# A change to a kernel

A Trainium2 kernel in raw Bass. Each change is traced through the code before it is run; then its result is given, and at the end why.

## The inputs

From the reference program:

~~~python
D_MODEL = 1024
BATCH = 1
SEQ = 512
DEPTH = 2
N_A_LAYERS = DEPTH // 2
N_B_LAYERS = DEPTH - N_A_LAYERS
EPS = 1e-6
CHUNK = 128
A_WIDTH = 2 * D_MODEL
A_GROUP_WIDTH = 256
A_GROUPS = A_WIDTH // A_GROUP_WIDTH
HEAD_DIM = 128
DILATED_GROUPS = ((128, 1), (512, 4), (2048, 16))
N_GROUPS = len(DILATED_GROUPS)
Q_HEADS_PER_GROUP = D_MODEL // HEAD_DIM
KV_HEADS_PER_GROUP = 2
Q_PER_KV = Q_HEADS_PER_GROUP // KV_HEADS_PER_GROUP
N_Q_HEADS = N_GROUPS * Q_HEADS_PER_GROUP
N_KV_HEADS = N_GROUPS * KV_HEADS_PER_GROUP
B_WIDTH = Q_HEADS_PER_GROUP * HEAD_DIM
BAND = 128
DEPTH_2 = 1
HEAD_DIM_2 = 64
FOX_HEADS = 8
DIFF_HEADS = 4
FOX_WIDTH = FOX_HEADS * HEAD_DIM_2
DIFF_WIDTH = DIFF_HEADS * 2 * HEAD_DIM_2
MIX_WIDTH = FOX_WIDTH + DIFF_WIDTH
IN_WIDTH = 3 * FOX_WIDTH + FOX_HEADS + 3 * DIFF_WIDTH
D_FF = ((8 * D_MODEL // 3 + 255) // 256) * 256
BLOCK_Q = 128
_drawn_inputs = setup_inputs
def setup_inputs(seed=0):
    out = dict(first_inputs(seed))
    for name, value in second_inputs(seed + 1).items():
        if name != "x":
            out[name + "_2"] = value
    return out
def setup_inputs(seed=0):
    import zlib
    import numpy as np
    out = dict(_drawn_inputs(seed))
    spreads = {}
    factors = {'a_ada_b': 8.0,
     'a_norm_g': 4.894,
     'a_sgu_g': 8.0,
     'a_b_spatial': 8.0,
     'kv_ada_b': 8.0,
     'kv_norm_g': 8.0,
     'k_norm_g': 8.0,
     'b_ada_b': 8.0,
     'b_norm_g': 8.0,
     'b_q_norm_g': 8.0,
     'ln1_g_2': 42.424,
     'ln2_g_2': 42.761,
     'b_f_2': 192.487,
     'fox_qk_g_2': 59.235,
     'diff_qk_g_2': 64.0,
     'diff_lam_2': 3.196,
     'diff_norm_g_2': 200.0}
    for name, (base, spread) in spreads.items():
        noise = np.random.default_rng([zlib.crc32(name.encode()), seed]).standard_normal(out[name].shape)
        drawn = base * np.exp(spread * noise) if base else spread * noise
        out[name] = __import__('jax').numpy.asarray(drawn.astype(out[name].dtype))
    for name, factor in factors.items():
        out[name] = (out[name] * factor).astype(out[name].dtype)
    return out
~~~

## The kernel

This version passes the check below. Parts that the changes do not touch are left out, as marked.

~~~python
import math
import numpy as np
import concourse.bass as bass
from concourse import mybir
from concourse.alu_op_type import AluOpType as ALU
F32 = mybir.dt.float32
F32R = mybir.dt.float32r
ACT = mybir.ActivationFunctionType
AX = mybir.AxisListType.X
P = 128
TOK = 512
TB = TOK // P
DM = 1024
KT = DM // P
# ... lines 15 to 17 left out
GROUPS = 8
QH = DM // P
# ... lines 20 to 26 left out
W_V = 0
W_UZ = W_V + 8
# ... lines 29 to 31 left out
W_OUTB = W_B + 16
W_Q2 = W_OUTB + 4
# ... lines 34 to 56 left out
def constants():
# ... lines 58 to 61 left out
    place = 4 * (n % 32) + n // 32
    apart = place[:, None] - place[None, :]
    d4 = 4 * (i - j)
# ... lines 65 to 71 stand in the diff
    slopes = np.broadcast_to(-np.array(SLOPES_B, np.float32), (P, 24))
    tiles = [ident, causal_t, np.where(d >= 0, d, FAR), np.where(i >= j, 0.0, -FAR), slopes]
    return [np.concatenate(part, axis=1).astype(np.float32) for part in (tiles, blocks)]
# ... lines 75 to 77 left out
NCONST = K_SLOPE + 24
def program(nc, d):
    base = 16512
# ... lines 81 to 99 stand in the diff
    consts = at("consts", [P, NCONST], take(4 * NCONST))
# ... lines 101 to 129 stand in the diff
    sq = [at(f"sq{s}", [P, TOK], T[s]) for s in range(2)]
    sq_first = [at(f"sq_first{s}", [P, TOK], off_h + 2 * KB * s) for s in range(8)]
    c_in = at("c_in", [1, DM], off_h + 16 * KB)
    one_row = at("one_row", [1, P], off_h + 24 * KB)
    idle = at("idle", [P, TOK], T[7], F32R)
    sq_a = [at("sq_a0", [P, TOK], T[2]), at("sq_a1", [P, TOK], T[6])]
    y0 = at("y0", [P, TOK], T[3])
    y0_half = at("y0_half", [P, TOK], T[4])
    sq_sum = at("sq_sum", [P, TOK], T[5])
# ... lines 139 to 145 stand in the diff
    ada_up = [at(f"ada_up{s}", [P, 2, DM], big + 8 * KB * s) for s in range(UP)]
    ada_v = [at(f"ada_v{s}", [P, DM], big + 32 * KB + 4 * KB * s) for s in range(4)]
    x_n = at("x_n", [P, KT, TOK], big + 48 * KB)
    h_full = at("h_full", [P, KT, TOK], big + 48 * KB)
    csil = [at("csil0", [P, DM], big + 68 * KB), at("csil1", [P, DM], T[0])]
    ws_t = at("ws_t", [P, GROUPS, P], big + 64 * KB)
    ada_out = [at(f"ada_out{s}", [P, DM], off) for s, off in enumerate((off_ada, off_ada + 4 * KB, big + 64 * KB, big + 68 * KB))]
    b_sp = at("b_sp", [P, GROUPS, P], off_blocks)
    gelu_u = [at(f"gelu_u{s}", [P, TOK], T[2 + s]) for s in range(2)]
    tanh_z = at("tanh_z", [P, TOK], T[4])
    mixed = [at(f"mixed{s}", [P, TOK], T[5 + s]) for s in range(2)]
    v_stage = [at(f"v_stage{s}", [P, TB, P], T[7 + s]) for s in range(2)]
# ... lines 158 to 182 stand in the diff
    m_lo = at("m_lo", [P, KT, TOK], big + 40 * KB, F32R)
# ... lines 184 to 196 stand in the diff
    gate_min = at("gate_min", [8, TOK], T[7])
    gate_log = at("gate_log", [8, TOK], T[7])
# ... lines 199 to 208 stand in the diff
    gu = [at(f"gu{s}", [P, TOK], T[4 + s]) for s in range(2)]
    G = [nc.alloc_psum_tensor(f"acc{n}", [P, TOK], F32) for n in range(4)]
    T0 = nc.alloc_psum_tensor("turn0", [P, TOK], F32)
    T1 = nc.alloc_psum_tensor("turn1", [P, TOK], F32)
    NB = nc.alloc_psum_tensor("norm", [P, TOK], F32)
    AD = nc.alloc_psum_tensor("ada", [P, TOK], F32)
    FIRST_KV = (G[2], G[3], T0, T1)
    FIRST_V = ((G[0], T0, G[1], T1), (G[2], AD, G[3], NB))
    def sem(name):
        return nc.alloc_semaphore(name)
    vecs_loaded, ones_ready, consts_loaded, ws_loaded = sem("vecs_loaded"), sem("ones_ready"), sem("consts_loaded"), sem("ws_loaded")
    x_loaded = [sem("x_loaded0"), sem("x_loaded1")]
    small_loaded, blocks_loaded, stored = sem("small_loaded"), sem("blocks_loaded"), sem("stored")
# ... lines 222 to 230 left out
    hi_done, lo_done = sem("hi_done"), sem("lo_done")
# ... lines 232 to 241 left out
    bias_done, bias_ready, pre_normed = sem("bias_done"), sem("bias_ready"), sem("pre_normed")
    v_sums_done, v_stat_dve, v_stat_act = sem("v_sums_done"), sem("v_stat_dve"), sem("v_stat_act")
    v_staged, mix_done, mix_freed = sem("v_staged"), sem("mix_done"), sem("mix_freed")
# ... lines 245 to 251 stand in the diff
    head_out, ybhi_done, yblo_done = sem("head_out"), sem("ybhi_done"), sem("yblo_done")
    wf_zeroed, wfhi_done, wflo_done, fg_done = sem("wf_zeroed"), sem("wfhi_done"), sem("wflo_done"), sem("fg_done")
    fgate_act, fgate_dve, c_turned, c_col_ready = sem("fgate_act"), sem("fgate_dve"), sem("c_turned"), sem("c_col_ready")
# ... lines 255 to 264 left out
        return N_2 + (8, 13, 18, 19)[a]
    UNITS2 = [(kind, qb) for qb in range(TB) for kind in (2, 0, 1)]
# ... lines 267 to 272 stand in the diff
        return tile.rearrange("p (i r) -> p r i", r=4)
    def four(tile):
# ... lines 275 to 278 left out
    TURNS += [[(c, lo) for c in pair for lo in (2 * P, 3 * P)] for pair in ((0, 1), (2, 3))]
    def s_reads(u):
        before = sum(2 if kind == 2 else 1 for kind, qb in UNITS2[:u])
        return before, before % 2
    block = nc.Block()
    with block:
        @block.sync
        def _(sp):
            weights, ada_weights = d["weights"], d["ada"]
            def load(u, par, used=2048):
# ... lines 289 to 291 left out
                sp.dma_start(w_raw[par][:, 0:used], src).then_inc(w_loaded[par], 16)
# ... lines 293 to 350 left out
            sp.dma_start(bf_col[:, :], d["b_f_2"].rearrange("a h -> h a")).then_inc(small_loaded, 16)
            sp.dma_start(wf_raw[:, :, :], d["forget"]).then_inc(small_loaded, 16)
            sp.dma_start(b_sp[:, :, :], d["a_b_spatial"][0].rearrange("g t -> (g t)").partition_broadcast(P)
                         .rearrange("p (g t) -> p g t", g=GROUPS)).then_inc(small_loaded, 16)
# ... lines 355 to 396 left out
        def _(pool):
            def stage(j, par):
                ge(pool, mix_done, j - 1)
                nc.gpsimd.tensor_tensor(v_stage[par][:, :, :], v[:, :, bass.ds(j * P, P)],
                                        v_stat[:, 5, :].unsqueeze(2).broadcast_to([P, TB, P]), ALU.mult).then_inc(v_staged, 1)
# ... lines 402 to 422 left out
            stage(1, 1)
            with pool.Fori(1, AT // 2) as i:
# ... lines 425 to 430 stand in the diff
            sum_squares(2, sq_sum[:, :], lambda m: sq[m % 2][:, :])
            sum_squares(3, sq_sum[:, :], lambda m: sq[m % 2][:, :])
        @block.scalar
        def _(act):
            eps_col = eps_tile[:, :]
            def to_hi(u, par, used=2048):
# ... lines 437 to 443 stand in the diff
                nc.scalar.activation(y0[:, :], total, ACT.Ln, scale=1.0 / count, bias=eps_col).then_inc(ln_done, 1)
                act.wait_ge(ln_done, k + 1)
# ... lines 446 to 450 left out
            def square(src, hi, full, bias=0.0):
# ... lines 452 to 459 left out
            def x_round(i, m, dilate=False):
                act.wait_ge(gs_done, (1, 3, 4)[i])
                if dilate:
                    nc.scalar.activation(four(h_hi[:, m, :]), dilated(x[:, m, :]), ACT.Identity, scale=gscale[:, m:m + 1]).then_inc(xghi_done, 1)
                else:
                    nc.scalar.activation(xg_hi[:, m, :], x[:, m, :], ACT.Identity, scale=gscale[:, m:m + 1]).then_inc(xghi_done, 1)
# ... lines 466 to 478 left out
            for kt in range(KT):
# ... lines 480 to 486 left out
                nc.scalar.activation(h_hi[:, kt, :], h_full[:, kt, :], ACT.Copy).then_inc(hhi_done, 1)
            def v_chunk(u, par, first=False):
                n = 2 * u + par - W_V
                for hb in range(2):
# ... lines 491 to 501 left out
                    for t in range(2 * hb, 2 * hb + 2):
                        act_v = nc.scalar.activation(v_sq[:, t, :], v[:, t, bass.ds(256 * n, 256)], ACT.Square,
                                                     accum_out=v_sums[:, t, bass.ds(n, 1)])
# ... lines 505 to 508 left out
            act.wait_ge(c2_loaded, 16)
            nc.scalar.activation(csil[1][:, :], csil[1][:, :], ACT.Silu).then_inc(csil_ready, 1)
# ... lines 511 to 517 stand in the diff
            act.preload_act_table_set("natural_log_exp_and_others")
            act.wait_ge(v_stat_dve, 1)
            nc.scalar.activation(v_stat[:, 1, :], v_stat[:, 0, :], ACT.Ln, scale=1.0 / AW, bias=eps_col).then_inc(v_stat_act, 1)
            act.wait_ge(v_stat_act, 1)
            nc.scalar.activation(v_stat[:, 2, :], v_stat[:, 1, :], ACT.Exp, scale=-0.5).then_inc(v_stat_act, 1)
            act.wait_ge(v_stat_act, 2)
            nc.scalar.activation(v_stat[:, 3, :], v_stat[:, 2, :], ACT.Square, scale=math.sqrt(0.5 / AW)).then_inc(v_stat_act, 1)
            act.wait_ge(lam_part, 2)
            nc.scalar.activation(lam_two[:, :], lam_two[:, :], ACT.Exp).then_inc(lam_exp, 1)
            def uz_pair(u):
                j = 2 * u - W_UZ
                for par in range(2):
# ... lines 530 to 537 left out
                    nc.scalar.activation(y_hi[:, j + par, :], mixed[par][:, :], ACT.Copy).then_inc(yhi_done, 1)
# ... lines 539 to 543 left out
            act.dma_start(blocks[:, :], d["blocks"]).then_inc(blocks_loaded, 16)
# ... lines 545 to 577 left out
            def head(n, p, mho, attend, project):
# ... lines 579 to 582 left out
                def z_start():
# ... lines 584 to 588 left out
                    nc.scalar.activation(z_b[1 - p][:, :], G[1][:, :], ACT.Copy).then_inc(z_freed, 1)
                def exps(c):
                    act.wait_ge(max_done, 4 * m + c + 1)
                    lo = P if c == 0 else 0
                    nc.scalar.activation(s_b[c][:, lo:256], s_b[c][:, lo:256], ACT.Exp, bias=row_stat[:, 0, 0, c:c + 1],
                                         accum_out=row_stat[:, 0, 1, c:c + 1])
                    nc.scalar.activation(s_b[c][:, 256:TOK], s_b[c][:, 256:TOK], ACT.Exp, bias=row_stat[:, 0, 0, 4 + c:5 + c],
                                         accum_out=row_stat[:, 0, 1, 4 + c:5 + c]).then_inc(exp_done, 1)
                def joint_exp():
                    act.wait_ge(far_ready, m + 1)
                    nc.scalar.activation(row_part[:, :, :], row_far[:, :, :], ACT.Exp).then_inc(far_exp, 1)
                def turn_copy(m, c):
# ... lines 601 to 603 left out
                    nc.scalar.activation(p_t[c % 2][:, 0:width], (T0, T1)[c % 2][:, 0:width], ACT.Copy).then_inc(pt_act, 1)
# ... lines 605 to 639 left out
            def out_round(n, p, mho):
                act.wait_ge(head_out, n - 1)
                nc.scalar.activation(yb_hi[:, mho + 4 * p, :], yb[:, :], ACT.Copy).then_inc(ybhi_done, 1)
# ... lines 643 to 666 left out
            act.wait_ge(acc_freed, 2 * W_Q2 - 15)
            square(pre[2], sq_hi_2, sq[0], w_shift[:, 0:1])
            def head_square(mi, bank):
                k = norm2(0, mi)
                act.wait_ge(mm_done, 2 * W_Q2 + mi + 1)
# ... lines 672 to 674 left out
            nc.scalar.activation(gate_abs[:, :], T0[0:8, :], ACT.Abs, bias=bf_col[:, :]).then_inc(fgate_act, 1)
# ... lines 676 to 683 left out
            def turn2_copy(n):
                act.wait_ge(turn2_done, n + 1)
                width = (UNITS2[n % 12][1] + 1) * P
                nc.scalar.activation(pt_2[n % 3][:, 0:width], T0[:, 0:width], ACT.Copy).then_inc(pt2_done, 1)
            def fox_round(a):
                act.wait_ge(pv2_done, 12 * a + 12)
                nc.scalar.activation(m_hi[:, a, :], AD[:, :], ACT.Copy).then_inc(mhi_done, 1)
# ... lines 691 to 695 left out
            def diff_round(a):
                act.wait_ge(rstd_done, norm_d(a) + 1)
                nc.scalar.activation(m_hi[:, 4 + a, :], d_out[:, :], ACT.Copy).then_inc(mhi_done, 1)
            def spread_load():
                act.wait_ge(cum_stored, 16)
                for kind in range(2):
                    rows = cum_dram.rearrange("(a k) t -> k a t", k=2)[kind]
                    act.dma_start(c_rows[kind][:, :, :], rows.partition_broadcast(P)).then_inc(c_row_loaded, 16)
# ... lines 704 to 768 left out
            def gate_up(u, f, par, first):
# ... lines 770 to 783 left out
                nc.scalar.activation(gu_hi[:, f, :], gu[par][:, :], ACT.Copy).then_inc(guhi_done, 1)
# ... lines 785 to 798 left out
        def _(dve):
            def f32(tile):
                return tile.bitcast(F32)
            def stt(out, in0, scalar, in1, op0, op1, **more):
                return nc.vector.scalar_tensor_tensor(out, in0, scalar, in1, op0, op1, **more)
# ... lines 804 to 811 stand in the diff
            def ada_v_units(u, par):
                for e in range(UNITS_V):
# ... lines 814 to 823 left out
            def add_bias(lo, hi):
                dve.wait_ge(ada_done, hi - FIRST_MODS)
                nc.vector.tensor_tensor(mods[:, lo:hi], mods[:, lo:hi], mod_bias[:, lo:hi], ALU.add).then_inc(mods_ready, 1)
            def gain(e, scale, g, have):
                dve.wait_ge(mods_ready, have)
                dve.wait_ge(hx_done, 8 * e)
                stt(gscale[:, :], mods[:, scale:scale + 8], 1.0, vecs[:, g:g + 8], ALU.add, ALU.mult).then_inc(gs_done, 1)
                dve.wait_ge(gs_done, e)
            def rstd_end(k, total, count, rstd=rstd):
# ... lines 833 to 835 left out
                stt(rstd[:, :], y0_half[:, :], 1.5, y0[:, :], ALU.subtract, ALU.mult, reverse0=True).then_inc(rstd_done, 1)
                dve.wait_ge(rstd_done, k + 1)
            def square_rest(n, hi, full, lo):
                dve.wait_ge(qsq_ready, n)
                nc.vector.tensor_tensor(lo[:, :], full[:, :], f32(hi[:, :]), ALU.subtract).then_inc(qlo_ready, 1)
# ... lines 841 to 846 left out
            def scale_last(k, out):
                dve.wait_ge(newton_done, k + 1)
                stt(out, y0_half[:, :], 1.5, out, ALU.subtract, ALU.mult, reverse0=True).then_inc(rstd_done, 1)
# ... lines 850 to 852 left out
            def h_scale(e, kt):
                ge(dve, hlo_done, 8 * e + kt - 1)
                stt(hx[kt % 2][:, :], x[:, kt, :], gscale[:, kt:kt + 1], x_rstd[:, :], ALU.mult, ALU.mult).then_inc(hx_done, 1)
            def x_norm(k, e, first):
                dve.wait_ge(y0_done, k + 1)
                dve.wait_ge(hlo_done, 8 * e - 1)
                stt(hx[0][:, :], x[:, 0, :], gscale[:, 0:1], y0[:, :], ALU.mult, ALU.mult).then_inc(hx_start, 1)
# ... lines 860 to 863 left out
                stt(hx[0][:, :], y0_half[:, :], 1.5, hx[0][:, :], ALU.subtract, ALU.mult, reverse0=True).then_inc(hx_done, 1)
                stt(x_rstd[:, :], y0_half[:, :], 1.5, y0[:, :], ALU.subtract, ALU.mult, reverse0=True).then_inc(rstd_done, 1)
                dve.wait_ge(rstd_done, k + 1)
            def h_rest(e, kt, shift, dilate, h=(h_hi, h_lo)):
                dve.wait_ge(hhi_done, 8 * e + kt + 1)
                src, hi, lo = hx[kt % 2][:, :], f32(h[0][:, kt, :]), h[1][:, kt, :]
                if dilate:
                    src, hi, lo = dilated(src), four(hi), four(lo)
                stt(lo, src, mods[:, shift + kt:shift + kt + 1], hi, ALU.add, ALU.subtract).then_inc(hlo_done, 1)
# ... lines 873 to 879 left out
            def x_rest(i, m, dilate=False):
                dve.wait_ge(xghi_done, 8 * i + m + 1)
                if dilate:
                    src, hi, lo = dilated(x[:, m, :]), four(f32(h_hi[:, m, :])), four(h_lo[:, m, :])
                else:
                    src, hi, lo = x[:, m, :], f32(xg_hi[:, m, :]), xg_lo[m][:, :]
                stt(lo, src, gscale[:, m:m + 1], hi, ALU.mult, ALU.subtract).then_inc(xglo_done, 1)
            def shift_split(i, shift):
                ge(dve, bias_done, i)
                nc.vector.tensor_scalar(sh_pair[:, :, 0:1], mods[:, shift:shift + 8].unsqueeze(2), 1.0, None, ALU.mult).then_inc(shift_ready, 1)
# ... lines 890 to 892 left out
            def shift_sum(i, n):
                dve.wait_ge(bias_done, i + 1)
                sums = AD[:, 0:2 * n].rearrange("p (h e) -> p h e", e=2)
                nc.vector.tensor_reduce(w_shift[:, 0:n], sums, AX, ALU.add).then_inc(bias_ready, 1)
            def rescale(n, acc, mm, dilate=False):
                dve.wait_ge(mm_done, mm)
                out, rows = pre[n][:, :], x_rstd[:, :]
                if dilate:
                    out, acc, rows = four(out), four(acc), dilated(rows)
                return nc.vector.tensor_tensor(out, acc, rows, ALU.mult).then_inc(acc_freed, 1)
            def update_x(m, acc, gate, mm, n, dilate=False):
                dve.wait_ge(mm_done, mm)
# ... lines 905 to 927 left out
            nc.vector.tensor_scalar(gains[:, 5:6], vecs[:, G_DN:G_DN + 1], 1.0 - LAM_INIT, None, ALU.mult).then_inc(gains_ready, 1)
# ... lines 929 to 936 left out
            for kt in range(KT):
                dve.wait_ge(hhi_done, kt + 1)
                nc.vector.tensor_tensor(h_lo[:, kt, :], h_full[:, kt, :], f32(h_hi[:, kt, :]), ALU.subtract).then_inc(hlo_done, 1)
# ... lines 940 to 944 left out
            tri = consts[:, K_TRI:K_TRI + P].unsqueeze(1).broadcast_to([P, GROUPS, P])
            nc.vector.tensor_tensor(ws_t[:, :, :], ws_t[:, :, :], tri, ALU.mult).then_inc(ws_ready, 1)
            dve.wait_ge(small_loaded, 64)
            for n in range(2):
                stt(lam_prod[:, 64 * n:64 * n + 64], lam_rows[:, 128 * n:128 * n + 64], 1.0,
                    lam_rows[:, 128 * n + 64:128 * n + 128], ALU.mult, ALU.mult, accum_out=lam_two[:, n:n + 1]).then_inc(lam_part, 1)
# ... lines 951 to 957 stand in the diff
            dve.wait_ge(v_sums_done, 2 * GROUPS)
            nc.vector.tensor_reduce(v_stat[:, 0, :], v_sums[:, :, :], AX, ALU.add).then_inc(v_stat_dve, 1)
            dve.wait_ge(v_stat_act, 3)
            dve.wait_ge(v_stat_dve, 1)
            stt(v_stat[:, 4, :], v_stat[:, 0, :], AW * EPS, v_stat[:, 3, :], ALU.add, ALU.mult).then_inc(v_stat_dve, 1)
            dve.wait_ge(v_stat_dve, 2)
            stt(v_stat[:, 5, :], v_stat[:, 4, :], 1.5, v_stat[:, 2, :], ALU.subtract, ALU.mult, reverse0=True).then_inc(v_stat_dve, 1)
            dve.wait_ge(lam_exp, 1)
            stt(neg_lam[:, :], lam_two[:, 1:2], -LAM_INIT, lam_two[:, 0:1], ALU.add, ALU.subtract).then_inc(lam_ready, 1)
            def uz_pair(u, cond):
                jj = 2 * u - W_UZ
                g = u - W_UZ // 2
                for par in range(2):
# ... lines 971 to 980 left out
                    stt(mix, (T0, T1)[par][:, :].rearrange("p (c t) -> p c t", c=TB), vecs[:, bass.ds(j + G_SGU, 1)],
                        b_sp[:, bass.ds(g, 1), :].broadcast_to([P, TB, P]), ALU.mult, ALU.add).then_inc(mix_freed, 1)
# ... lines 983 to 986 left out
                    nc.vector.tensor_tensor(y_lo[:, :, bass.ds(j * P, P)], mix,
                                            f32(y_hi[:, j, :]).rearrange("p (c t) -> p c t", c=TB),
                                            ALU.subtract).then_inc(ylo_done, 1)
# ... lines 990 to 1024 left out
            for half in range(2):
                dve.wait_ge(mm_done, 2 * W_KV + 3 + half)
                nc.vector.tensor_copy(v_turn[:, 2 * half, :], FIRST_KV[2 * half][:, 0:256])
                nc.vector.tensor_copy(v_turn[:, 2 * half + 1, :], FIRST_KV[2 * half + 1][:, 0:256]).then_inc(acc_freed, 1)
# ... lines 1029 to 1061 left out
            dve.wait_ge(blocks_loaded, 16)
# ... lines 1063 to 1065 left out
            def head_rest(n, p, mho):
                dve.wait_ge(ybhi_done, n - 1)
                nc.vector.tensor_tensor(yb_lo[:, mho + 4 * p, :], yb[:, :], f32(yb_hi[:, mho + 4 * p, :]), ALU.subtract).then_inc(yblo_done, 1)
            def head(n, p, mh, mho, attend, project):
# ... lines 1070 to 1087 left out
                def logits(c):
# ... lines 1089 to 1094 left out
                    lo = P if c == 0 else 0
# ... lines 1096 to 1107 left out
                def step(i):
# ... lines 1109 to 1132 left out
                def weigh(side, c):
                    lo, hi = (P if c == 0 else 0, 256) if side == 0 else (256, TOK)
# ... lines 1135 to 1310 left out
            def v2_copy(t, half):
                dve.wait_ge(mm_done, 2 * (W_Q2 + 3 * t) + half + 5)
# ... lines 1313 to 1321 left out
            nc.vector.tensor_copy(c_col[:, :, :], T1[:, 0:32].rearrange("p (t h) -> p t h", t=TB)).then_inc(c_col_ready, 1)
# ... lines 1323 to 1327 left out
            for t in range(1, 5):
# ... lines 1329 to 1331 left out
                for u in range(13):
# ... lines 1333 to 1353 left out
                    if project and u in (3, 5, 7, 9):
                        mi = u // 2 - 1
                        kn, tile = norm2(t, mi), qk[t % 2][mi][:, :]
                        scale_first(kn, tile, G[mi % 2][:, :], gains[:, 1 + mi:2 + mi]).then_inc(acc_freed, 1)
# ... lines 1358 to 1388 left out
            def gate_up_first():
# ... lines 1390 to 1395 left out
                nc.vector.tensor_scalar(pre[0][:, :], pre[0][:, :], w_shift[:, 0:1], 0.5, ALU.add, ALU.mult).then_inc(pre_normed, 1)
# ... lines 1397 to 1400 left out
                stt(gu[0][:, :], pre[1][:, :], w_shift[:, 1:2], tanh_g[0][:, :], ALU.add, ALU.mult).then_inc(pre_normed, 1)
                dve.wait_ge(guhi_done, 1)
                nc.vector.tensor_tensor(gu_lo[:, 0, :], gu[0][:, :], f32(gu_hi[:, 0, :]), ALU.subtract).then_inc(gulo_done, 1)
            def gate_up(u, f, par, first):
# ... lines 1405 to 1412 left out
                nc.vector.tensor_tensor(gu_lo[:, f, :], gu[par][:, :], f32(gu_hi[:, f, :]), ALU.subtract).then_inc(gulo_done, 1)
# ... lines 1414 to 1432 left out
        def _(pe):
            def mm(out, lhsT, rhs, start, stop):
                return nc.tensor.matmul(out, lhsT, rhs, start=start, stop=stop)
# ... lines 1436 to 1442 left out
            def columns(out, par, half, kts, hi, lo_kt, pieces=None):
                n = 256 if kts <= KT else P
                wh = w_hi[par][:, 0:kts * n].rearrange("p (k n) -> p k n", k=kts)
                wl = w_lo[par][:, 0:kts * n].rearrange("p (k n) -> p k n", k=kts)
                for kt in pieces or range(kts):
                    a_hi, a_lo = wh[:, kt, P * half:P * half + P], wl[:, kt, P * half:P * half + P]
                    mm(out, a_hi, hi[:, kt, :], kt == 0, False)
                    mm(out, a_hi, lo_kt(kt), False, False)
                    last = mm(out, a_lo, hi[:, kt, :], False, kt == kts - 1)
# ... lines 1452 to 1460 stand in the diff
                pe.wait_ge(lo_done, 2 * u + par - 1)
            def h_ready(e, kt):
                pe.wait_ge(hlo_done, 8 * e + kt + 1)
            def add_squares(k, norm, sq=sq):
                pe.wait_ge(sq_added, 6 * k + 6)
                pe.wait_ge(newton_done, norm)
                mm(NB[:, :], ones, sq_sum[:, :], True, False)
                pe.wait_ge(sq_ready, 8 * k + 8)
                mm(NB[:, :], ones, sq[1][:, :], False, True).then_inc(sum_done, 1)
            def xg_lo_of(m):
                return xg_lo[m][:, :]
            def shift_bias(i, par, halves):
                pe.wait_ge(shift_ready, 2 * i + 2)
                wh = w_hi[par][:, :].rearrange("p (k n) -> p k n", k=KT)
                wl = w_lo[par][:, :].rearrange("p (k n) -> p k n", k=KT)
# ... lines 1476 to 1500 left out
            for n in range(2):
                mm(G[n][:, :], one_row[:, :], c_in[:, TOK * n:TOK * n + TOK], True, True).then_inc(c_spread_in, 1)
# ... lines 1503 to 1522 left out
            for kt in range(KT):
# ... lines 1524 to 1526 left out
                for par in range(2):
                    for t in range(TB):
                        last = mm(FIRST_V[par][t][:, 0:256], h_full[:, kt, P * t:P * t + P], w_first[par][:, kt, :], kt == 0, kt == KT - 1)
# ... lines 1530 to 1537 stand in the diff
                    mm(out, h_hi[:, kt, s], wl[:, kt, 0:n], False, False)
                for kt in range(KT):
                    h_ready(0, kt)
                    last = mm(out, h_lo[:, kt, s], wh[:, kt, 0:n], False, kt == KT - 1)
                return last
            v_pair(1, True)
            with pe.Fori(2, W_UZ // 2) as u:
                v_pair(u)
            def uz_pair(u):
                jj = 2 * u - W_UZ
                for par in range(2):
                    j = jj + par
                    chunk_ready(u, par)
                    if isinstance(u, int):
                        pe.wait_ge(v_gelu_done, 2 * (W_UZ - 2 + par) + 2)
                    else:
                        pe.wait_ge(acc_freed, 2 * j - 2)
                    for half in range(2):
                        columns(G[2 * par + half][:, :], par, half, KT, h_hi, h_lo_of).then_inc(mm_done, 1)
# ... lines 1557 to 1580 left out
            def sum_squares(k, n, lhs, hi, lo):
# ... lines 1582 to 1584 left out
                mm(NB[:, :], lhs[:, :], lo[:, :], False, True).then_inc(sum_done, 1)
            def k_squares(c, half):
                sum_squares(N_K + 2 * c + half, 2 * c + half + 1, ones_r, sq_hi_k[half], sq_lo_k[half])
            for c in range(NKV // 2):
# ... lines 1589 to 1591 left out
                else:
                    chunk_ready(w // 2, 0)
                    for half in range(2):
# ... lines 1595 to 1601 left out
                        columns(G[half][:, :], 0, half, KT, hk_hi, hk_lo_of, range(split_at, KT)).then_inc(mm_done, 1)
                        if (c, half) == (1, 0):
                            k_squares(0, 1)
                if c == 0:
                    chunk_ready(w // 2, 1)
# ... lines 1607 to 1613 stand in the diff
                if c == 1:
                    k_squares(1, 0)
                chunk_ready(w // 2, 1)
# ... lines 1617 to 1623 stand in the diff
            def head(n, p, attend, project, prior):
                m, q = n - 1, 1 - p
# ... lines 1626 to 1660 left out
                def scores(c):
# ... lines 1662 to 1667 left out
                    for b in (c - 1, c):
                        if b >= 0:
                            lo = P * (b - c + 1)
                            mm(bank[:, lo:lo + P], q_n[q][0][:, s], natural(k_t[:, q, :], b), True, True)
# ... lines 1672 to 1681 stand in the diff
                        pe.wait_ge(pt_act, 4 * m + c - 1)
                    for b, (tile, lo) in enumerate(TURNS[c]):
                        turned = nc.tensor.transpose((T0, T1)[c % 2][:, P * b:P * b + P], s_b[tile][:, lo:lo + P], ident)
# ... lines 1685 to 1736 left out
            def early_output(half, kts, heads):
# ... lines 1738 to 1740 left out
                else:
                    pe.wait_ge(z_freed, QH)
# ... lines 1743 to 1754 left out
            def output(w0, hi, lo_kt, lo_made, rest, early, between=None):
                late = tuple(kt for kt in range(KT) if kt not in early)
                for c, kts in ((1, early), *((0, (kt,)) for kt in rest), (1, late), (2, range(KT)), (3, range(KT))):
                    w = w0 + c
                    chunk_ready(*divmod(w, 2))
                    if c == 0:
                        pe.wait_ge(lo_made, KT - len(rest) + rest.index(kts[0]) + 1)
# ... lines 1762 to 1772 left out
            pe.wait_ge(s_freed, 4 * QH)
# ... lines 1774 to 1779 left out
            pe.wait_ge(acc_freed, 2 * W_Q2 - 16)
# ... lines 1781 to 1806 left out
            def values2(n):
# ... lines 1808 to 1814 left out
                if u == 0:
                    pe.wait_ge(acc_freed, 2 * (W_Q2 + 3 * a) - 10)
# ... lines 1817 to 1950 left out
def layout(inputs):
# ... lines 1952 to 1959 left out
    def span(w, lo, n=256):
# ... lines 1961 to 2002 left out
    rows = [src[name].reshape(-1, P) for name in ("a_norm_g", "kv_norm_g", "b_norm_g", "ln1_g_2", "ln2_g_2", "a_sgu_g",
# ... lines 2004 to 2006 left out
    tiles, blocks = constants()
# ... lines 2008 to 2022 left out
~~~

## The check

Each version is built for the chip and then run in the instruction-level simulator with its race detector on. The run must end, and the outputs must be finite and agree with the reference within bounds. A version can fail by a data race, a semaphore race, a deadlock, NaN or inf, wrong values, a read of memory that it has not written, or a refusal by the build. The simulator fills memory that was never written with NaN and refuses most reads of bytes that still belong to an earlier tile.

## Change 1, to the kernel above

~~~diff
--- before.py
+++ after.py
@@ -65,7 +65,7 @@
     blocks = [np.where(apart <= 0, apart + P, FAR), np.where(apart >= 0, apart, FAR)]
     blocks.append(np.where(d4 >= 0, d4, FAR))
     blocks.append(np.where((d4 >= 0) & (d4 % 16 == 0), d4, FAR))
-    blocks += [(i == 32 * e + j % 32) * 1.0 for e in range(4)]
+    blocks.append((i % 32 == j % 32) * 1.0)
     blocks.append((i // 32 == np.arange(4)[None, :]) * 1.0)
     x = np.arange(TOK)[None, :]
     d = i + TOK - P - x
@@ -81,19 +81,36 @@
     top = [base]
     def at(name, shape, off, dt=F32):
         return nc.alloc_sbuf_tensor_at(name, shape, dt, offset=off)
-    def take(nbytes):
+    def take(nbytes, step=64):
         off = top[0]
-        top[0] += (nbytes + 63) // 64 * 64
+        top[0] += (nbytes + step - 1) // step * step
         return off
+    def place(rest):
+        top[0] += (rest - top[0]) % 256
+        return top[0]
     KB = 1024
     x = at("x", [P, KT, TOK], take(16 * KB))
     off_h = take(32 * KB)
     h_hi = at("h_hi", [P, KT, TOK], off_h, F32R)
     h_lo = at("h_lo", [P, KT, TOK], off_h + 16 * KB, F32R)
     w_raw = [at(f"w_raw{s}", [P, 2048], take(8 * KB)) for s in range(2)]
-    off_whi, off_wlo = [take(8 * KB) for s in range(2)], [take(8 * KB) for s in range(2)]
+    off_whi, off_wlo = [0, 0], [0, 0]
+    v_sums, row_far = at("v_sums", [P, TB, GROUPS], take(128)), at("row_far", [P, 2, 8], take(64))
+    off_whi[0] = place(128)
+    take(8 * KB)
+    v_stat, row_part = at("v_stat", [P, 8, TB], take(128)), at("row_part", [P, 2, 8], take(64))
+    off_whi[1] = place(128)
+    take(8 * KB)
+    row_stat, sh_pair = at("row_stat", [P, 2, 2, 8], take(128)), at("sh_pair", [P, KT, 2], take(64), F32R)
+    off_wlo[0] = place(128)
+    take(8 * KB)
+    c_col, stat2 = at("c_col", [P, TB, 8], take(128)), at("stat2", [P, 3, 2, 2], take(64))
+    off_wlo[1] = place(128)
+    take(8 * KB)
     w_hi = [at(f"w_hi{s}", [P, 2048], off_whi[s], F32R) for s in range(2)]
     w_lo = [at(f"w_lo{s}", [P, 2048], off_wlo[s], F32R) for s in range(2)]
+    wv_hi = [at(f"wv_hi{s}", [P, 2048], off_whi[s] - 64, F32R) for s in range(2)]
+    wv_lo = [at(f"wv_lo{s}", [P, 2048], off_wlo[s] - 64, F32R) for s in range(2)]
     w_first = [at("w_first0", [P, KT, 256], off_whi[1]), at("w_first1", [P, KT, 256], off_wlo[1])]
     off_ada = take(8 * KB)
     ada_raw = [at(f"ada_raw{s}", [P, DM], off_ada + 4 * KB * s) for s in range(2)]
@@ -101,29 +118,21 @@
     vecs = at("vecs", [P, NVEC + NMOD], take(4 * (NVEC + NMOD)))
     mod_bias = vecs[:, NVEC:NVEC + NMOD]
     mods = at("mods", [P, NMOD], take(4 * NMOD))
-    gains = at("gains", [P, 8], take(32))
-    gscale = at("gscale", [P, 8], take(32))
+    gains = at("gains", [P, 8], take(32, 32))
+    gscale = at("gscale", [P, 8], take(32, 32))
     off_rstd = take(2 * KB)
     x_rstd = at("x_rstd", [P, TOK], off_rstd)
-    v_sums = at("v_sums", [P, TB, GROUPS], take(128))
-    v_stat = at("v_stat", [P, 8, TB], take(128))
-    row_stat = at("row_stat", [P, 2, 2, 8], take(128))
     row_spread = at("row_spread", [P, 16, 4], take(256))
-    row_far = at("row_far", [P, 2, 8], take(64))
-    row_part = at("row_part", [P, 2, 8], take(64))
-    row_max, row_sum, row_inv, row_weight = [at(f"row_{name}", [P, 8], take(32)) for name in ("max", "sum", "inv", "weight")]
-    stat2 = at("stat2", [P, 3, 2, 2], take(64))
-    lam_inv = at("lam_inv", [P, 2], take(8))
-    lam_two = at("lam_two", [P, 2], take(8))
-    neg_lam = at("neg_lam", [P, 1], take(4))
-    c_col = at("c_col", [P, TB, 8], take(128))
-    sh_pair = at("sh_pair", [P, KT, 2], take(64), F32R)
-    w_shift = at("w_shift", [P, 2], take(8))
-    bf_col = at("bf_col", [8, 1], take(4))
+    row_max, row_sum, row_inv, row_weight = [at(f"row_{name}", [P, 8], take(32, 32)) for name in ("max", "sum", "inv", "weight")]
+    lam_inv = at("lam_inv", [P, 2], take(8, 32))
+    lam_two = at("lam_two", [P, 2], take(8, 32))
+    neg_lam = at("neg_lam", [P, 1], take(4, 32))
+    w_shift = at("w_shift", [P, 2], take(8, 32))
+    bf_col = at("bf_col", [8, 1], take(4, 32))
     wf_raw = at("wf_raw", [P, KT, 8], take(256))
     ones_r = at("ones_r", [P, P], take(4 * P), F32R)
     half_r = at("half_r", [P, P], take(4 * P), F32R)
-    eps_tile = at("eps_tile", [P, 1], take(4))
+    eps_tile = at("eps_tile", [P, 1], take(4, 32))
     ident, ones = consts[:, K_ID:K_ID + P], ones_r[:, :].bitcast(F32)
     tmp0 = take(18 * KB)
     T = [tmp0 + 2 * KB * s for s in range(9)]
@@ -139,7 +148,8 @@
     rstd = at("rstd", [P, TOK], T[6])
     hx = [at(f"hx{s}", [P, TOK], T[7 + s]) for s in range(2)]
     off_blocks = take(4 * (8 * P + 4))
-    big = top[0]
+    big = place(128)
+    keys, mid, up = big + 64, big + 96, big + 96
     v = at("v", [P, TB, AW], big)
     y_lo = at("y_lo", [P, TB, AW], big, F32R)
     y_hi = at("y_hi", [P, AT, TOK], big + 32 * KB, F32R)
@@ -158,25 +168,26 @@
     v_sq = at("v_sq", [P, TB, 256], T[2])
     k_t = at("k_t", [P, NKV, TOK], big)
     v_b = at("v_b", [P, TB, NKV * P], big + 12 * KB)
-    hk_hi = at("hk_hi", [P, KT, TOK], big + 24 * KB, F32R)
-    hk_lo = at("hk_lo", [P, KT, TOK], big + 40 * KB, F32R)
-    yb_hi = at("yb_hi", [P, QH, TOK], big + 24 * KB, F32R)
-    yb_lo = at("yb_lo", [P, QH, TOK], big + 40 * KB, F32R)
-    q_n = [[at(f"q_n{s}_{n}", [P, TOK], (big + 68 * KB, off_rstd, T[1])[n] if s == 0 else big + (56 + 2 * n) * KB) for n in range(3)]
+    hk_hi = at("hk_hi", [P, KT, TOK], keys + 24 * KB, F32R)
+    hk_lo = at("hk_lo", [P, KT, TOK], keys + 40 * KB, F32R)
+    yb_hi = at("yb_hi", [P, QH, TOK], mid + 24 * KB, F32R)
+    yb_lo = at("yb_lo", [P, QH, TOK], mid + 40 * KB, F32R)
+    q_n = [[at(f"q_n{s}_{n}", [P, TOK], (up + 68 * KB, off_rstd, T[1])[n] if s == 0 else up + (56 + 2 * n) * KB) for n in range(3)]
            for s in range(2)]
     v_turn = at("v_turn", [P, TB, 256], off_ada + 4 * KB)
     s_b = [at(f"s_b{c}", [P, TOK], off_ada + 2 * KB * c) for c in range(4)]
-    p_t = [at(f"p_t{c}", [P, TOK], big + (62 + 2 * c) * KB) for c in range(2)]
+    p_t = [at(f"p_t{c}", [P, TOK], up + (62 + 2 * c) * KB) for c in range(2)]
     z_b = [at("z_b0", [P, TOK], T[2]), at("z_b1", [P, TOK], T[5])]
-    sq_hi_k = [at(f"sq_hi_k{s}", [P, TOK], big + (56 + 2 * s) * KB, F32R) for s in range(2)]
-    sq_lo_k = [at(f"sq_lo_k{s}", [P, TOK], big + (60 + 2 * s) * KB, F32R) for s in range(2)]
-    sq_hi_q, sq_lo_q = at("sq_hi_q", [P, TOK], big + 66 * KB, F32R), at("sq_lo_q", [P, TOK], big + 70 * KB, F32R)
+    sq_hi_k = [at(f"sq_hi_k{s}", [P, TOK], up + (56 + 2 * s) * KB, F32R) for s in range(2)]
+    sq_lo_k = [at(f"sq_lo_k{s}", [P, TOK], up + (60 + 2 * s) * KB, F32R) for s in range(2)]
+    sq_hi_q, sq_lo_q = at("sq_hi_q", [P, TOK], up + 66 * KB, F32R), at("sq_lo_q", [P, TOK], up + 70 * KB, F32R)
     z_t = at("z_t", [P, TOK], T[7])
     yb = at("yb", [P, TOK], T[8])
-    blocks = at("blocks", [P, 8 * P + 4], off_blocks)
+    blocks = at("blocks", [P, 5 * P + 4], off_blocks)
     bias_blocks = blocks[:, 0:4 * P]
-    spread = [blocks[:, P * (4 + e):P * (5 + e)] for e in range(4)]
-    own_quarter = blocks[:, 8 * P:8 * P + 4]
+    spread = blocks[:, 4 * P:5 * P]
+    own_quarter = blocks[:, 5 * P:5 * P + 4]
+    row_apart = at("row_apart", [P, 4, 16], off_blocks + 4 * (5 * P + 8))
     qk = [[at(f"qk{s}_{n}", [P, TOK], big + (4 * s + n) * 2 * KB) for n in range(4)] for s in range(2)]
     v_2 = [at(f"v2{s}", [P, TB, 2 * P], big + (16 + 4 * s) * KB) for s in range(2)]
     m_hi = at("m_hi", [P, KT, TOK], big + 24 * KB, F32R)
@@ -184,13 +195,13 @@
     c_rows = [at(f"c_rows{kind}", [P, 4, TOK], big + (24 + 16 * kind) * KB) for kind in range(2)]
     c_row = [c_rows[n % 2][:, n // 2, :] for n in range(8)]
     cum_dram = nc.dram_tensor("cum_rows", (8, TOK), F32, kind="Internal").ap()
-    sq_hi_2, sq_lo_2 = at("sq_hi_2", [P, TOK], T[2], F32R), at("sq_lo_2", [P, TOK], big + 70 * KB, F32R)
-    s_2 = [at(f"s_2{s}", [P, 2, TOK], off) for s, off in enumerate((big + 56 * KB, big + 60 * KB, off_blocks))]
-    pt_2 = [at(f"pt_2{s}", [P, TOK], big + 64 * KB + 2 * KB * s) for s in range(3)]
+    sq_hi_2, sq_lo_2 = at("sq_hi_2", [P, TOK], T[2], F32R), at("sq_lo_2", [P, TOK], up + 70 * KB, F32R)
+    s_2 = [at(f"s_2{s}", [P, 2, TOK], off) for s, off in enumerate((up + 56 * KB, up + 60 * KB, off_blocks))]
+    pt_2 = [at(f"pt_2{s}", [P, TOK], up + 64 * KB + 2 * KB * s) for s in range(3)]
     lam_rows = at("lam_rows", [P, 256], T[8])
     lam_prod = at("lam_prod", [P, 128], T[8] + KB)
-    wf_hi = at("wf_hi", [P, KT, P], big + 56 * KB, F32R)
-    wf_lo = at("wf_lo", [P, KT, P], big + 60 * KB, F32R)
+    wf_hi = at("wf_hi", [P, KT, P], up + 56 * KB, F32R)
+    wf_lo = at("wf_lo", [P, KT, P], up + 60 * KB, F32R)
     gate_abs = at("gate_abs", [8, TOK], T[5])
     gate_exp = at("gate_exp", [8, TOK], T[5])
     gate_ln = at("gate_ln", [8, TOK], T[5])
@@ -199,10 +210,10 @@
     gate_one = at("gate_one", [8, TOK], off_ada + 6 * KB)
     cum = at("cum", [8, TOK], T[8])
     d_out = at("d_out", [P, TOK], T[7])
-    assert big + 72 * KB <= 229344, big
+    assert up + 72 * KB <= 229344, up
     pre = [at(f"pre{s}", [P, TOK], off_ada + 2 * KB * s) for s in range(3)]
     xg_hi = at("xg_hi", [P, KT, TOK], big, F32R)
-    xg_lo = [at(f"xg_lo{m}", [P, TOK], big + (16 + 2 * m if m < 4 else 56 + 2 * m) * KB, F32R) for m in range(KT)]
+    xg_lo = [at(f"xg_lo{m}", [P, TOK], big + (16 + 2 * m) * KB if m < 4 else up + (56 + 2 * m) * KB, F32R) for m in range(KT)]
     gu_hi = at("gu_hi", [P, FF1, TOK], big, F32R)
     gu_lo = at("gu_lo", [P, FF1, TOK], big + 32 * KB, F32R)
     tanh_g = [at(f"tanh_g{s}", [P, TOK], T[2 + s]) for s in range(2)]
@@ -245,7 +256,7 @@
     gelu_done, tanh_done, uz_done = sem("gelu_done"), sem("tanh_done"), sem("uz_done")
     y_done, yhi_done, ylo_done = sem("y_done"), sem("yhi_done"), sem("ylo_done")
     qk_done, s_freed, max_done, exp_done = sem("qk_done"), sem("s_freed"), sem("max_done"), sem("exp_done")
-    spread_done, joint_step, far_ready, far_exp = sem("spread_done"), sem("joint_step"), sem("far_ready"), sem("far_exp")
+    apart_done, spread_done, joint_step, far_ready, far_exp = sem("apart_done"), sem("spread_done"), sem("joint_step"), sem("far_ready"), sem("far_exp")
     p_ready, turn_done, v_placed = sem("p_ready"), sem("turn_done"), sem("v_placed")
     pt_act, pv_done = sem("pt_act"), sem("pv_done")
     z_exp, z_freed, z_part = sem("z_exp"), sem("z_freed"), sem("z_part")
@@ -267,6 +278,11 @@
     def ge(eng, semaphore, value):
         if not isinstance(value, int) or value > 0:
             eng.wait_ge(semaphore, value)
+    V_CHUNKS = (*range(2, 8), *(W_Q2 + 3 * t + 2 for t in range(4)))
+    def weights_at(u, par):
+        if isinstance(u, int) and 2 * u + par in V_CHUNKS:
+            return wv_hi[par], wv_lo[par]
+        return w_hi[par], w_lo[par]
     def next_chunk(u, par):
         return (u, 1) if par == 0 else (u + 1, 0)
     def dilated(tile):
@@ -425,6 +441,14 @@
                 for par in range(2):
                     stage(2 * i + par, par)
             sum_squares(1, sq_sum[:, :], lambda m: sq_a[m % 2][:, :])
+            def quarters(m):
+                pool.wait_ge(exp_done, 4 * m + 4)
+                ge(pool, spread_done, m)
+                stats = row_stat[:, 0, :, :].rearrange("p k n -> p (k n)").unsqueeze(1).broadcast_to([P, 4, 16])
+                nc.gpsimd.tensor_tensor(row_apart[:, :, :], stats, own_quarter.unsqueeze(2).broadcast_to([P, 4, 16]), ALU.mult).then_inc(apart_done, 1)
+            pool.wait_ge(blocks_loaded, 16)
+            for m in range(QH):
+                quarters(m)
             pool.wait_ge(pv_done, 4 * QH)
             nc.gpsimd.memset(wf_hi[:, :, :].bitcast(F32), 0.0).then_inc(wf_zeroed, 1)
             nc.gpsimd.memset(wf_lo[:, :, :].bitcast(F32), 0.0).then_inc(wf_zeroed, 1)
@@ -437,7 +461,7 @@
                 act.wait_ge(w_loaded[par], 16 * u)
                 if not (isinstance(u, int) and 2 * u + par == 2):
                     act.wait_ge(mm_done, 4 * u + 2 * par - 2)
-                nc.scalar.activation(w_hi[par][:, 0:used], w_raw[par][:, 0:used], ACT.Copy).then_inc(hi_done, 1)
+                nc.scalar.activation(weights_at(u, par)[0][:, 0:used], w_raw[par][:, 0:used], ACT.Copy).then_inc(hi_done, 1)
             def rstd_start(k, total, count, whole=False):
                 act.wait_ge(sum_done, k + 1)
                 ge(act, rstd_done if whole else newton_done, k)
@@ -511,7 +535,7 @@
             to_hi(2, 0)
             v_chunk(1, 0)
             v_chunk(1, 1)
-            with act.Fori(2, W_UZ // 2) as u:
+            for u in range(2, W_UZ // 2):
                 for par in range(2):
                     to_hi(*next_chunk(u, par))
                     v_chunk(u, par)
@@ -804,8 +828,8 @@
             def to_lo(u, par, used=2048):
                 dve.wait_ge(hi_done, 2 * u + par - 1)
                 ge(dve, lo_done, 2 * u + par - 2)
-                nc.vector.tensor_tensor(w_lo[par][:, 0:used], w_raw[par][:, 0:used], f32(w_hi[par][:, 0:used]), ALU.subtract)\
-                    .then_inc(lo_done, 1)
+                hi, lo = weights_at(u, par)
+                nc.vector.tensor_tensor(lo[:, 0:used], w_raw[par][:, 0:used], f32(hi[:, 0:used]), ALU.subtract).then_inc(lo_done, 1)
             def unit(k, tile, cond):
                 stt(tile[:, :], tile[:, :], 1.0, csil[cond][:, :], ALU.mult, ALU.mult,
                     accum_out=mods[:, bass.ds(k + FIRST_MODS, 1)]).then_inc(ada_done, 1)
@@ -951,7 +975,7 @@
             to_lo(2, 0)
             ada_v_units(1, 0)
             ada_v_units(1, 1)
-            with dve.Fori(2, W_UZ // 2) as u:
+            for u in range(2, W_UZ // 2):
                 for par in range(2):
                     to_lo(*next_chunk(u, par))
                     ada_v_units(u, par)
@@ -1452,9 +1476,9 @@
                 return last
             def h_lo_of(kt):
                 return h_lo[:, kt, :]
-            def rows(out, par, t, lo, n, pieces=range(KT), h=(h_hi, h_lo)):
-                wh = w_hi[par][:, :].rearrange("p (k n) -> p k n", k=KT)
-                wl = w_lo[par][:, :].rearrange("p (k n) -> p k n", k=KT)
+            def rows(out, par, t, lo, n, pieces=range(KT), h=(h_hi, h_lo), w=(wv_hi, wv_lo)):
+                wh = w[0][par][:, :].rearrange("p (k n) -> p k n", k=KT)
+                wl = w[1][par][:, :].rearrange("p (k n) -> p k n", k=KT)
                 s = slice(P * t, P * t + P)
                 return split(out, lambda kt: (h[0][:, kt, s], h[1][:, kt, s], wh[:, kt, lo:lo + n], wl[:, kt, lo:lo + n]), KT, pieces)
             def chunk_ready(u, par):
@@ -1530,8 +1554,8 @@
                         if kt == KT - 1 and t % 2 == 1:
                             last.then_inc(mm_done, 1)
             def rows_late(out, par, t, n):
-                wh = w_hi[par][:, :].rearrange("p (k n) -> p k n", k=KT)
-                wl = w_lo[par][:, :].rearrange("p (k n) -> p k n", k=KT)
+                wh = wv_hi[par][:, :].rearrange("p (k n) -> p k n", k=KT)
+                wl = wv_lo[par][:, :].rearrange("p (k n) -> p k n", k=KT)
                 s = slice(P * t, P * t + P)
                 for kt in range(KT):
                     mm(out, h_hi[:, kt, s], wh[:, kt, 0:n], kt == 0, False)
@@ -1607,7 +1631,7 @@
                     for kt in range(KT):
                         h_ready(1, kt)
                         for t in range(TB):
-                            last = rows(FIRST_KV[t][:, 0:256], 1, t, 0, 256, (kt,), h=(hk_hi, hk_lo))
+                            last = rows(FIRST_KV[t][:, 0:256], 1, t, 0, 256, (kt,), (hk_hi, hk_lo), (w_hi, w_lo))
                             if kt == KT - 1 and t % 2 == 1:
                                 last.then_inc(mm_done, 1)
                     continue
@@ -1617,7 +1641,7 @@
                 for half in range(2):
                     pe.wait_ge(acc_freed, 2 * w + half - 17)
                     for t in range(2):
-                        last = rows(G[2 + half][:, 256 * t:256 * t + 256], 1, 2 * half + t, 0, 256, h=(hk_hi, hk_lo))
+                        last = rows(G[2 + half][:, 256 * t:256 * t + 256], 1, 2 * half + t, 0, 256, range(KT), (hk_hi, hk_lo), (w_hi, w_lo))
                     last.then_inc(mm_done, 1)
                     if half == 0:
                         k_squares(c, 1)
@@ -1672,10 +1696,8 @@
                     mm(bank[:, 256:384], q_n[q][1][:, s], k_t[:, 2 + q, s], True, True)
                     mm(bank[:, 384:512], q_n[q][2][:, s], k_t[:, 4 + q, s], True, True).then_inc(qk_done, 1)
                 def spread_stats():
-                    pe.wait_ge(exp_done, 4 * m + 4)
-                    for e in range(4):
-                        out = mm(T1[:, 16 * e:16 * e + 16], spread[e], row_stat[:, 0, :, :].rearrange("p k n -> p (k n)"), True, True)
-                    out.then_inc(spread_done, 1)
+                    pe.wait_ge(apart_done, m + 1)
+                    mm(T1[:, 0:64], spread, row_apart[:, :, :].rearrange("p c n -> p (c n)"), True, True).then_inc(spread_done, 1)
                 def turn(c):
                     pe.wait_ge(p_ready, 4 * m + c + 1)
                     if c >= 2:
~~~

### Trace

1. Hunks in order.
- `constants`: four `spread` blocks become one, `i % 32 == j % 32`; `blocks` shrinks to 5·128+4 columns.
- `take` gains `step`; `place` aligns mod 256; small stats go into gaps before `w_hi`/`w_lo`; new `wv_hi`/`wv_lo` lie 64 bytes below them.
- Small tiles packed at 32 bytes.
- `big = place(128)`, `keys`, `mid`, `up`: `hk_*` move +64; those of `yb_*`, `q_n`, `p_t`, `sq_*`, `s_2`, `pt_2`, `wf_*`, `xg_lo[4..7]` that stood on `big` move +96; new `row_apart`.
- New semaphore `apart_done`; `V_CHUNKS`, `weights_at`.
- Pool: `quarters` writes `row_apart`.
- ACT `to_hi` and DVE `to_lo` use `weights_at`; two `Fori` become `range`.
- PE: `rows` defaults to `wv_*`, `rows_late` reads `wv_*`, KV calls pass `w_*`; `spread_stats` is one matmul into `T1[:, 0:64]`.

2. Weight layout. 16512 mod 256 = 128. After `x`, `h`, `w_raw` (64 KiB) top is 82048. `v_sums` 82048–82176, `row_far` 82176–82240; 82240 mod 256 = 64, so `place(128)` gives 82304. `wv_hi[0]` starts at 82240, exactly the end of `row_far`, and ends at 90432, inside `w_hi[0]` (82304–90496). `v_stat` 90496, `row_part` 90624–90688, `off_whi[1]` 90752, `wv_hi[1]` 90688. The pattern repeats: `off_wlo` 99200 and 107648, top 115840. No `wv_*` tile touches a stat tile.

3. Space. `off_ada` 115840, `consts` at 124032. The old layout reached `consts` at 82048+32768+8192 = 123008, so +1024 here. Removed further down: 128·3+64+64+64+128+64 = 768; twelve tiles go from 64 to 32 bytes: −384. Net −128 before `place(128)`, then up to 255 of padding plus 96. `K_SLOPE`, `NVEC`, `NMOD` are left out, so the total cannot be formed; growth is at most about 220 bytes against `assert up + 72 * KB <= 229344`. Starts at multiples of 32 satisfy the element alignment the Trainium skill ("SBUF — State Buffer") requires.

4. Do writer and reader agree on `wv` versus `w`? `V_CHUNKS` holds 2..7 and `W_Q2+2, +5, +8, +11`. ACT: `to_hi(2, 0)` is chunk 4; loop u=2 gives (2,1)=5, (3,0)=6; u=3 gives (3,1)=7, (4,0)=8=`W_UZ`, which goes to `w_hi`. DVE walks the same chunks, with u now an int so `weights_at` resolves. PE `v_pair` runs u=1,2,3, chunks 2..7, through `rows`/`rows_late`, on `wv_*`. `uz_pair` uses `columns` on `w_*` from chunk 8. `v2_copy` waits on `2 * (W_Q2 + 3 * t) + half + 5`, the increments of chunk `W_Q2+3t+2`, matching the list. The `to_hi` calls for those chunks are left out; the DVE loop `for t in range(1, 5)` is a Python loop. The KV calls pass `(w_hi, w_lo)` for chunks outside the list, so both sides match.

5. Are the overlapping names ordered? `to_hi` waits `mm_done >= 4u+2par-2`: chunk 8 waits 14, the end of chunk 6's matmuls on `wv_hi[0]`. `to_lo` follows `hi_done`. The 64-byte shift stays inside the same slot plus its own gap, so this wait covers both names. The skipped wait for chunk 2 concerns par 0, whose `wv_hi[0]` does not overlap `w_first` (`off_whi[1]`, `off_wlo[1]`); chunk 3 waits `mm_done >= 4`, the four `FIRST_V` increments.

6. Spread arithmetic. Old: T1[j, 16e+n] = stat[32e + j%32, n]. New: `row_apart[i, c, n]` = stat[i, n]·(i//32 == c); the matmul sums over i with i%32 == j%32, leaving stat[32c + j%32, n] in column 16c+n. The added terms are products with zero, exact for finite stats. Same 64 columns, one `start=True` matmul, one `spread_done` per head as before.

7. `row_apart` bytes. Offset `off_blocks + 2592`, after `blocks` (2576 bytes), 256 bytes long, within the 4112 taken. It aliases `b_sp` earlier and `s_2[2]` later. Pool writes all [4,16] before the matmul reads. The first write follows `blocks_loaded >= 16` and `exp_done >= 4`; the old `blocks` DMA overwrote all of `b_sp` under the same ordering. Operands are SBUF only, legal for GpSimd.

8. Pool–PE handshake. m=0: Pool waits `exp_done >= 4`, no `spread_done` wait, increments `apart_done` to 1; PE waits 1. m=3: waits 16 and `spread_done >= 3` (matmul 2 finished reading `row_apart`), increments to 4. m=7: 32, 7, then 8. Each semaphore has one producer in order. Is `row_stat` rewritten for head m+1 while Pool reads? Formerly the PE read it and signalled `spread_done`; now that signal follows `apart_done`, so any chain through `spread_done` covers Pool's read. The DVE lines 1087–1135 are left out. The removed `pe.wait_ge(exp_done, 4m+4)` holds transitively for the T1 write. Pool's earlier `sum_squares(1, …)` serves the update before attention, and the `pv_done` wait comes after all heads, so no cycle shows.

9. New overlaps from the shifts. The danger is a shifted tile spilling into an unshifted neighbour.
- `hk_hi` big+24K+64, above `v_b` (ends big+24K). `hk_lo` ends big+56K+64, below `sq_hi_k` at big+56K+96.
- `yb_lo` ends big+56K+96, exactly `q_n[1][0]`. `q_n[1]`, `p_t`, `sq_hi_q`, `q_n[0][0]`, `sq_lo_q` share `up` and stay adjacent.
- `xg_lo[0..3]` occupy big+16K..24K, below `yb_hi`; `xg_lo[4..7]` up+64K..72K.
- Layer 2: `m_lo` ends big+56K; `s_2[0]`, `s_2[1]`, `pt_2`, `wf_*`, `sq_lo_2` all sit on `up`.

10. Cross-phase pairs. `ada_out[2]`, `ada_out[3]` (big+64K..72K) are unshifted. `sq_lo_k[1]` now ends at big+64K+96, 96 bytes into `ada_out[2]`, which it did not touch before. Is that a race? `ada_out` feeds `mods` during the layer A output; `sq_lo_k` is written after K matmuls, which need `gscale` from `mods`, and x after that output. The users of `ada_out` are left out. `wf_lo` spills likewise but is zeroed after `pv_done >= 32`. `xg_lo[4]` at up+64K overlaps `wf_lo` neither before nor now. `m_lo` and `c_rows[1]` start at big+40K, now 96 bytes inside `yb_hi`; `c_rows` load after `cum_stored`, which follows layer 2's forget-gate matmuls and hence the output matmuls that read `yb_*`. `gu_lo` at big+32K, read in the feed-forward, keeps its extent; `xg_lo[4]` starts at big+64K+96, higher than before, so no overlap is added.

11. Weighing. No printed line shows a certain fault. Chunk naming agrees on ACT, DVE and PE; the spread matmul gives the same values. Possible faults rest on unprinted lines: first the `sq_lo_k[1]` spill into `ada_out[2]` (race), then a layer-2 `to_hi` with a register u (stale read), then the space assertion. The riskiest new access is Pool's write of `row_apart`, closed by `ge(pool, spread_done, m)` and `pe.wait_ge(apart_done, m + 1)`. A pass is the forecast.

Verdict before the run: it passes the check (chance of passing: 66 in 100).

### Result

The version passed the check. It also gave the right result on a Trainium2 chip.

## Why change 1 passed

A near version read memory that it had not written, or went out of bounds:

~~~text
RuntimeError: Attempt to read data for sbuf tensor wf_lo_202 (id: 159) accessed memory that's potentially conflicting with
  - xg_lo4_219 (line 83, 
~~~

From that version to this one:

~~~diff
--- before.py
+++ after.py
@@ -214,5 +214,5 @@
     pre = [at(f"pre{s}", [P, TOK], off_ada + 2 * KB * s) for s in range(3)]
     xg_hi = at("xg_hi", [P, KT, TOK], big, F32R)
-    xg_lo = [at(f"xg_lo{m}", [P, TOK], big + (16 + 2 * m if m < 4 else 56 + 2 * m) * KB, F32R) for m in range(KT)]
+    xg_lo = [at(f"xg_lo{m}", [P, TOK], big + (16 + 2 * m) * KB if m < 4 else up + (56 + 2 * m) * KB, F32R) for m in range(KT)]
     gu_hi = at("gu_hi", [P, FF1, TOK], big, F32R)
     gu_lo = at("gu_lo", [P, FF1, TOK], big + 32 * KB, F32R)
~~~

The change shifts a family of tiles from `big` to `up = big + 96`. It holds only if every tile that starts where a shifted one ends, and is alive with it, moves up at least as far. The pair that decided here is `wf_lo` and `xg_lo[4]`.

`wf_lo` is [P, 8, 128] at 4 bytes, 4 KiB from `up + 60 * KB`, so it ends at `up` + 64 KiB. In this version `xg_lo[4]` starts at `up + (56 + 2 * m) * KB` with m = 4, which is `up` + 64 KiB. The tiles touch and share no byte, as in the original kernel, where both stood on `big`.

The near version left `xg_lo[4..7]` at `big + (56 + 2 * m) * KB`. `xg_lo[4]` then started 96 bytes below the end of `wf_lo`, covering the last 24 elements of each partition's `wf_lo` row. Pool zeroes `wf_lo` after `pv_done` reaches `4 * QH`, and `x_rest` writes `xg_lo[m]`. The message names this pair: a read of `wf_lo_202` conflicting with `xg_lo4_219`. The reader is likely the forget-gate matmul; its lines are left out.

The rule comes from the check and the message: for most reads, bytes read under one tile's name must not belong to another tile at that read. On a chip those 96 bytes would likely hold `xg_lo[4]` data (not run).

The trace in hindsight. Step 10 held the deciding check: `xg_lo[4]` at up+64K overlaps `wf_lo` "neither before nor now", resting on the offsets of step 9. The trace gave it one clause and named `row_apart` as the riskiest access instead.

Steps 3, 4, 8 and 10 rested partly on left-out lines. The result settles them for this run: the space assertion holds, the layer-2 chunks find matching `wv_*` or `w_*` names, and `row_stat` is not rewritten under Pool's read. The 96-byte spill of `sq_lo_k[1]` into `ada_out[2]` stands in the passing version and raised no race.

To carry over. When a change moves a group of hand-placed SBUF tiles by a small offset, list every tile that was adjacent to a moved one, including those whose offset sits inside a conditional expression. Recompute both ends in bytes for each pair that is alive at the same time.
